# A change to a kernel

A Trainium2 kernel in Tile. Each change is traced through the code before it is run; then its result is given, and at the end why.

## The inputs

From the reference program:

~~~python
D_MODEL = 2048
BATCH = 1
SEQ = 128
DEPTH = 1
DEC_BATCH = 1
DEC_SEQ = 512
PAST_LEN = 256
GRID_W = 64
D_MIX = D_MODEL
D_CHUNK = D_MIX // 2
D_SSM = D_MIX - D_CHUNK
CHUNK = 128
CHUNK_HEADS = 8
CHUNK_HEAD_DIM = D_CHUNK // CHUNK_HEADS
SSM_GROUP = 16
N_SSM_GROUPS = D_SSM // SSM_GROUP
SSM_STATE = 64
D_IN = 2 * D_CHUNK + D_SSM
D_FF = 4 * D_MODEL
N_MOD = 6
EPS = 1e-6
DT_MIN = 1e-3
DT_MAX = 1e-1
kernel_name = "hybrid_chunkmlp_s5_prefix_diffusion_step"
_first_inputs = setup_inputs
_narrow_inputs = setup_inputs
~~~

The reference program's inputs, by name, type and shape:

~~~text
x_prompt: float32 [1, 128, 2048]
x_sample: float32 [1, 512, 2048]
state_ssm: float32 [1, 1, 2, 2, 64, 64]
c: float32 [1, 2048]
c_ctx: float32 [2048]
w_ada: float32 [1, 2048, 12288]
b_ada: float32 [1, 12288]
g_pre_mix: float32 [1, 2048]
w_in: float32 [1, 2048, 3072]
chunk_w_s: float32 [1, 8, 128, 128]
chunk_b_s: float32 [1, 8, 128]
chunk_g_v: float32 [1, 1024]
ssm_lam_re: float32 [1, 2, 64, 64]
ssm_lam_im: float32 [1, 2, 64, 64]
ssm_log_dt: float32 [1, 2, 64]
ssm_b_re: float32 [1, 2, 64, 64, 16]
ssm_b_im: float32 [1, 2, 64, 64, 16]
ssm_c_re: float32 [1, 2, 64, 16, 64]
ssm_c_im: float32 [1, 2, 64, 16, 64]
ssm_d: float32 [1, 1024]
w_glu: float32 [1, 1024, 1024]
b_glu: float32 [1, 1024]
g_out_a: float32 [1, 1024]
g_out_b: float32 [1, 1024]
w_out: float32 [1, 2048, 2048]
g_post_mix: float32 [1, 2048]
g_pre_ffn: float32 [1, 2048]
w_ff1: float32 [1, 2048, 8192]
w_ff2: float32 [1, 8192, 2048]
g_post_ffn: float32 [1, 2048]
~~~

## The kernel

This version passes the check below. Parts that the changes do not touch are left out, as marked.

~~~python
import numpy as np
import concourse.bass as bass
from concourse import mybir
F32 = mybir.dt.float32
F32R = mybir.dt.float32r
I32 = mybir.dt.int32
BF16 = mybir.dt.bfloat16
AF = mybir.ActivationFunctionType
OP = mybir.AluOpType
PSUM = bass.MemoryType.PSUM
DRAM = bass.MemoryType.DRAM
D = 2048
NK = D // 128
NT = 640
NTB = 5
DC = 1024
NG = 64
GH = 16
NS = 64
L = 8
NJ = 81
DFF = 8192
NP1 = DFF // 256
NSB = NP1 // 4
EPS = 1e-6
WPRIO = 4000
# ... lines 27 to 29 left out
def build(nc, tc, a, out, tap=None):
    tap = tap or {}
    V = nc.vector
    S = nc.scalar
    G = nc.gpsimd
    T = nc.tensor
    pools = [tc.tile_pool(name="main", bufs=1), tc.tile_pool(name="dram", bufs=1, space=DRAM),
             tc.tile_pool(name="psum", bufs=1, space=PSUM, reuse_waits="tile")]
    main, dr, pp = [p_.__enter__() for p_ in pools]
    frc = tc.tile_pool(name="fr", bufs=1, reuse_waits="tile")
    fr = frc.__enter__()
    def a20(shape, dt, name):
        return fr.tile(shape, dt, name=name, tag="a20", bufs=4)
    def a40(shape, dt, name):
        return fr.tile(shape, dt, name=name, tag="a40", bufs=1)
    def pm(name="pm"):
        return pp.tile([128, 512], F32, name=name, tag="pm", bufs=4)
    def px(name="px"):
        return pp.tile([128, 512], F32, name=name, tag="px", bufs=3)
    def pq(name="pq"):
        return pp.tile([128, 512], F32, name=name, tag="pq", bufs=1)
    def const(name, shape, src, eng=None):
# ... lines 52 to 55 left out
        return dr.tile(shape, F32, name=name)
# ... lines 57 to 64 left out
    x2d = dram("x2d", [NSB, 7, 128, 2, 4, 320])
    cv = const("cv", [128, NK, 2], a["cvec"], nc.sync)
    vec = const("vec", [128, 176], a["vecs"], nc.sync)
    ident = const("ident", [128, 128], a["ident"])
    ones = main.tile([128, 1], F32, name="ones")
# ... lines 70 to 72 left out
    def square_mean(src, acc, pool=main, tag="t25"):
# ... lines 74 to 85 left out
    def rsqrt(dst, ssq, n, scale):
        ms = main.tile([128, n], F32, name="rs_m", tag="rs_m", bufs=2)
        V.tensor_scalar(ms, ssq, scale, EPS, op0=OP.mult, op1=OP.add)
        it = main.tile([128, n], I32, name="rs_i", tag="rs_i", bufs=2)
        V.tensor_scalar(it, ms.bitcast(I32), 1, None, op0=OP.logical_shift_right)
# ... lines 91 to 99 left out
    def rsqrt1(dst, a_, b_):
        t = main.tile([128, 4], F32, name="rs1", tag="rs1", bufs=4)
        ms, mh, y, q = [t[:, i:i + 1] for i in range(4)]
        it = y.bitcast(I32)
        V.tensor_scalar(ms, a_, b_, EPS, op0=OP.add, op1=OP.add)
        V.tensor_scalar(it, ms.bitcast(I32), 1, None, op0=OP.logical_shift_right)
# ... lines 106 to 111 left out
    wcount = {"r": 0, "h": 0, "l": 0}
    def wtile(kind, shape, dt):
        tags = wtags[kind]
        n = wcount[kind]
        wcount[kind] += 1
        tot = sum(b for _, _, b in tags)
        i = n % tot
        for pool, tag, b in tags:
            if i < b:
                return pool.tile(shape, dt, name=f"w{kind}", tag=tag, bufs=b)
            i -= b
    def load_w(src, n1, n2, prio=WPRIO):
        with tc.high_priority(offset=prio):
            raw = wtile("r", [128, n1, n2], F32)
            nc.sync.dma_start(raw, src)
            hi = wtile("h", [128, n1, n2], F32R)
            lo = wtile("l", [128, n1, n2], F32R)
# ... lines 129 to 134 left out
        for i, (st, mv) in enumerate(((hi, ah), (hi, al), (lo, ah))):
# ... lines 136 to 138 left out
    def ws(wv, c0, nk, ah, al, tr=FULL):
        ps = [pm(f"ws{i}") for i in range(len(tr))]
        for k0 in range(0, nk, 8):
            hi, lo = load_w(wv[:, k0:k0 + 8, c0:c0 + 128], 8, 128)
# ... lines 143 to 146 left out
    modF = main.tile([128, 3, NK, 2], F32, name="modF")
# ... lines 148 to 157 left out
    def ada2(mods, ap_):
        for m in mods:
            for c in range(4):
                acc = ap_.tile([128, 512], F32, name="aacc", tag="aacc", bufs=1)
                cs = slice(m * D + c * 512, m * D + (c + 1) * 512)
                p = pq("adaq")
                for q in range(8):
                    w = ap_.tile([128, 2, 512], F32, name="aw", tag="aw", bufs=2)
                    nc.sync.dma_start(w, wada[:, 2 * q:2 * q + 2, cs])
                    ada_mm(p, w, 2 * q)
                    if q % 2:
                        yield
                S.activation(acc, p, AF.Copy)
                p = pq("adap")
                if m > 2:
                    V.tensor_tensor(modF[:, m - 3, c * 4:(c + 1) * 4, :], ada_cols(p, acc),
                                    bada(m)[:, c * 4:(c + 1) * 4].unsqueeze(2).broadcast_to([128, 4, 2]), op=OP.add)
                else:
                    T.matmul(p[0:2, :], sel2, acc, start=True, stop=True)
                    r = ap_.tile([2, 512], F32, name="arow", tag="aw", bufs=2)
                    r2 = ap_.tile([2, 512], F32, name="arow2", tag="aw", bufs=2)
                    nc.sync.dma_start(r, a["b_ada"][m:m + 1, c * 512:(c + 1) * 512].partition_broadcast(2))
                    nc.sync.dma_start(r2, a["g_post"][0:1, c * 512:(c + 1) * 512].partition_broadcast(2))
                    V.tensor_add(r, p[0:2, :], r)
                    V.tensor_mul(r, r, r2)
                    nc.sync.dma_start(gd[:, c * 512:(c + 1) * 512], r)
                if c == 3:
                    ada_done.add(m)
                yield
    bgs = {"it": iter(()), "n": 0}
    ada_done = set()
    def need(*mods):
        while not ada_done.issuperset(mods):
            next(bgs["it"])
    def bg():
        for _ in range(bgs["n"]):
            next(bgs["it"], None)
    p0c = tc.tile_pool(name="p0", bufs=1, reuse_waits="tile")
# ... lines 196 to 200 left out
    for tb in range(NTB):
        src = a["x_prompt"] if tb == 0 else a["x_sample"][(tb - 1) * 128:tb * 128, :]
# ... lines 203 to 211 left out
    diag = main.tile([128, NTB, 128], F32, name="diag", tag="diag")
    for tb in range(NTB):
# ... lines 214 to 226 left out
    def modulate(src, tbs, A_, S_, k, th, tl, act=False):
        t0, t1 = tbs[0] * 128, tbs[-1] * 128 + 128
        f = main.tile([128, NT], F32, name="hf", tag="t25", bufs=2)
        for g0 in range(0, len(tbs), 4) if 0 not in tbs or len(tbs) < 5 else (0, 1):
            grp = tbs[g0:g0 + 4] if not (0 in tbs and len(tbs) == 5) else (tbs[:1], tbs[1:])[g0]
# ... lines 232 to 244 left out
    ALL = list(range(NTB))
# ... lines 246 to 250 left out
    def h_chunk(kc0, nk):
# ... lines 252 to 258 left out
        for m in (1, 0):
# ... lines 260 to 264 left out
            acc = p0.tile([128, w], F32, name="acs", tag="acs", bufs=2)
# ... lines 266 to 268 left out
        for k in range(kc0, kc0 + nk):
            yy, c0 = y[k // 8], (k % 8) * 128
# ... lines 271 to 277 left out
    def u_chunk(kc0, nk):
        kb = slice(kc0, kc0 + nk)
        cpl = 8 // nk
        for cb in range(8):
            if cb % cpl == 0:
                whi, wlo = load_w(w_in[:, kb, 2 * DC + cb * 128:2 * DC + (cb + cpl) * 128], nk, cpl * 128, 0)
            ps = [pm("ub"), pm("ub")]
            for k in range(kc0, kc0 + nk):
                ws_mm(ps, whi, wlo, k, k - kc0, (cb % cpl) * 128, ah, al, k == kc0, k == kc0 + nk - 1, FULL)
            if kc0 + nk < NK:
                for p_, (t0, n) in zip(ps, FULL):
                    dst = uacc[:, cb, t0:t0 + n]
# ... lines 290 to 330 left out
        V.tensor_scalar(t, xc, 1.4426950408889634, MAG, op0=OP.mult, op1=OP.add)
# ... lines 332 to 337 left out
        V.tensor_scalar(i, t.bitcast(I32), 23, None, op0=OP.logical_shift_left)
        V.scalar_tensor_tensor(dst, e, 1.0, i.bitcast(F32), op0=OP.add, op1=OP.mult)
# ... lines 340 to 356 left out
    V.tensor_tensor(wa, wa, w, op=OP.max)
# ... lines 358 to 364 left out
    for lo_, n in ((1, 1), (2, 2), (4, 4)):
        for d in range(2):
# ... lines 367 to 370 left out
            t1 = p0.tile([128, 4, NG], F32, name="pt", tag="acs", bufs=2)
# ... lines 372 to 374 left out
            t2 = p0.tile([128, 4, NG], F32, name="pt", tag="acs", bufs=2)
# ... lines 376 to 396 left out
    pac = tc.tile_pool(name="pa", bufs=1, reuse_waits="tile")
    pa = pac.__enter__()
    pg = tc.tile_pool(name="pg", bufs=1, reuse_waits="tile")
    g_ = pg.__enter__()
    for i, nm in enumerate(("b1", "b2")):
# ... lines 402 to 405 left out
    for s in range(0, 128, 32):
        b1, b2 = g3(btab[:, 0, s * GH:(s + 32) * GH]), g3(btab[:, 1, s * GH:(s + 32) * GH])
        u1 = g_.tile([128, 32, GH], F32, name="u1", tag="go", bufs=4)
        u2 = g_.tile([128, 32, GH], F32, name="u2", tag="go", bufs=4)
        V.tensor_tensor(u1, b2, e_b(ei, s), op=OP.mult)
        V.tensor_tensor(u2, b1, e_b(ei, s), op=OP.mult)
        V.tensor_tensor(b1, b1, e_b(er, s), op=OP.mult)
        V.tensor_add(b1, b1, u1)
        V.tensor_tensor(b2, b2, e_b(er, s), op=OP.mult)
        V.tensor_sub(b2, b2, u2)
    for i, nm in enumerate(("c1", "c2")):
# ... lines 417 to 427 left out
    def gen_unit(u, kp):
        g0 = u * 4
        O = [g_.tile([128, 4, 9, GH], F32, name="O", tag="go", bufs=4) for _ in range(2)]
        for d in range(2):
            s0, st = (0, 1) if d == 0 else (8, -1)
            t2 = g_.tile([128, 4, 9, GH], F32, name="t2", tag="gt2", bufs=4)
            V.tensor_tensor(O[d], ch(ctab, 0, d, g0, 9), pw(Nre, d, g0, s0, st, 9), op=OP.mult)
            G.tensor_tensor(t2, ch(ctab, 1, d, g0, 9), pw(Nim, d, g0, s0, st, 9), op=OP.mult)
            V.tensor_add(O[d], O[d], t2)
            nc.sync.dma_start(od[u][:, d * 512:(d + 1) * 512].rearrange("p (g x) -> p g x", g=4),
                              O[d][:, :, 1 - d:9 - d, :].rearrange("p g s c -> p g (s c)"))
        for g in range(4):
            for d in range(2):
                o = O[0][:, g, 0:8, :] if d == 0 else O[1][:, g, 1:9, :]
                c0 = (u % 2) * 256 + d * 128
                T.matmul(kp[32 * g:32 * g + 32, c0:c0 + 128], mkap(btab, (d * NG + g0 + g) * GH, [[1, 32]]),
# ... lines 444 to 446 left out
        S.activation(ks[:, 7:15, :], pv[:, 0], AF.Copy)
        S.activation(ks[:, 0:7, :], pv[:, 1, 0:7, :], AF.Copy)
        V.tensor_add(ks[:, 7, :], ks[:, 7, :], pv[:, 1, 7, :])
        V.scalar_tensor_tensor(ks[:, 7, :], id16, d16[:, u:u + 1], ks[:, 7, :], op0=OP.mult, op1=OP.add)
        nc.sync.dma_start(kd[u], ks.rearrange("p s c -> p (s c)"))
        St = g_.tile([128, 2, 4, 8, GH], F32, name="St", tag="gs", bufs=2)
        for d in range(2):
            s0, st = (0, 1) if d == 0 else (7, -1)
            t2 = g_.tile([128, 4, 8, GH], F32, name="t3", tag="gt2", bufs=4)
            V.tensor_tensor(St[:, d], ch(btab, 0, d, g0, 8), pw(Nre, d, g0, s0, st, 8), op=OP.mult)
            G.tensor_tensor(t2, ch(btab, 1, d, g0, 8), pw(Nim, d, g0, s0, st, 8), op=OP.mult)
            V.tensor_add(St[:, d], St[:, d], t2)
        SS = g_.tile([128, 2, 512], F32, name="SS", tag="gss", bufs=1)
        for d in range(2):
            p = px("sp")
            for g in range(4):
                T.transpose(p[:, g * 128:(g + 1) * 128], St[:, d, g].rearrange("p s c -> p (s c)"), ident)
            S.activation(SS[:, d, :], p, AF.Copy)
        nc.sync.dma_start(sd[u], SS.rearrange("p d c -> p (d c)"))
    for k in range(16):
        if k % 2 == 0:
            kp = px("kp")
        gen_unit(k, kp)
    pg.__exit__(None, None, None)
    pbc = tc.tile_pool(name="pb", bufs=1, reuse_waits="tile")
    pb = pbc.__enter__()
# ... lines 473 to 478 left out
    JS = NJ + 1
    X = a40([128, 2, NG, JS], F32, "X")
    def u_load(half):
        U = pb.tile([128, HG, NJ], F32, name="U", tag="U", bufs=2)
        for tq in range(8):
            nc.sync.dma_start(U[(7 - tq) * GH:(8 - tq) * GH], udv[tq][:, half * HG:(half + 1) * HG, :])
        return U
    def s5_in(d, Us):
        for g in range(NG):
# ... lines 488 to 490 left out
            if g % 6 == 0:
                n = min(6, NG - g)
                p = px("x1p")
            T.matmul(p[:, (g % 6) * NJ:(g % 6 + 1) * NJ], st_[:, g % 4, :], Us[g // HG][:, g % HG, :], start=True, stop=True)
            if g % 6 == n - 1:
                pv = p[:, 0:n * NJ].rearrange("p (g j) -> p g j", j=NJ)
                dst = X[:, d, g + 1 - n:g + 1, (1 - d):(1 - d) + NJ]
                if g // 6 % 2:
                    V.tensor_copy(dst, pv)
                else:
                    S.activation(dst, pv, AF.Copy)
    def s5_scan():
        Lre, Lim = lam8[:, 0], lam8[:, 1]
        for j in range(64):
            ops = []
            for f0, b0, n, first in ((0, 16, 16, 1), (17, 81, 64, 0)):
                if not first <= j < n:
                    continue
                def slot(f, b, p0=0, p1=128):
                    return mkap(X[p0:p1], f, [[NG * JS + b - f, 2], [JS, NG]])
                pf, pb_ = f0 + j, b0 - j
# ... lines 512 to 514 left out
                ops.append((
# ... lines 516 to 521 left out
            for i in range(5):
                for o in ops:
                    o[i]()
    def s5_out(half, U):
        G0 = half * HG
        for u in range(HG // 4):
            uu = half * 8 + u
            t_ = pb.tile([128, 4, 128], F32, name="t_", tag="so", bufs=6)
            for g in range(4):
                nc.sync.dma_start(t_[:, g, :], bass.AP(tensor=kd.tensor, offset=kd.offset + (uu * 128 + g * 32) * 240,
                                                       ap=[[GH, 8], [240, GH], [1, 128]]))
            o_ = [pb.tile([128, 4, 128], F32, name="o_", tag="so", bufs=6) for _ in range(2)]
            for d in range(2):
                nc.sync.dma_start(o_[d].rearrange("p g c -> p (g c)"), od[uu][:, d * 512:(d + 1) * 512])
            p = px("yp")
            for g in range(4):
# ... lines 538 to 540 left out
                T.matmul(o, t_[:, g, :], U[:, gg, :], start=True, stop=False)
                T.matmul(o, o_[0][:, g, :], X[:, 0, gx, 0:NJ], start=False, stop=False)
                T.matmul(o, o_[1][:, g, :], X[:, 1, gx, 1:1 + NJ], start=False, stop=True)
            S.activation(U[:, u * 4:u * 4 + 4, :], p[:, 0:4 * NJ].rearrange("p (g j) -> p g j", j=NJ), AF.Copy)
        for tq in range(8):
            nc.sync.dma_start(ydv[tq][:, G0:G0 + HG, :], U[tq * GH:(tq + 1) * GH])
    def tok_rms(sq, dst):
        p = px("trms")
        for tb in range(NTB):
            T.matmul(p[:, tb:tb + 1], sq[:, tb * 128:(tb + 1) * 128], ones[:, 0:1], start=True, stop=True)
        s_ = main.tile([128, NTB], F32, name="trs", tag="trs", bufs=2)
        V.tensor_copy(s_, p[:, 0:NTB])
        rsqrt(dst, s_, NTB, 1.0 / DC)
    def split(src, k, g, th, tl):
        S.activation(th[:, k, :], src, AF.Copy, scale=g)
        V.tensor_scalar(src, src, g, None, op0=OP.mult)
        V.tensor_sub(tl[:, k, :], src, th[:, k, :].bitcast(F32))
    vd = dram("vd", [DC, NT])
    yad = dram("yad", [DC, NT])
    vr = main.tile([128, NTB], F32, name="vr")
    ra = main.tile([128, NTB], F32, name="ra")
    sqs = diag.rearrange("p a b -> p (a b)")
    def add_square(h, src):
        if h == 0:
            S.activation(sqs, src, AF.Square)
        else:
# ... lines 567 to 572 stand in the diff
        for n in range(2):
            S.activation(t[:, n * 320:(n + 1) * 320], pv[n][:, :320], AF.Copy)
        nc.sync.dma_start(vd[h * 128:(h + 1) * 128], t)
        add_square(h, t)
    tok_rms(sqs, vr)
    with tc.high_priority(offset=1000):
        Us = [u_load(0), u_load(1)]
        for d in range(2):
            s5_in(d, Us)
        V.memset(X[:, 0, :, 0:1], 0.0)
        V.tensor_copy(X[:, 0, :, 17:18], h0[:, 0, :].unsqueeze(2))
        V.tensor_copy(X[:, 1, :, 81:82], h0[:, 1, :].unsqueeze(2))
        s5_scan()
# ... lines 586 to 592 stand in the diff
        nc.sync.dma_start(wst, a["w_s"][:, h, :])
        bsb = pb.tile([128, 128], F32, name="bsb", tag="bsb", bufs=2)
        nc.sync.dma_start(bsb, a["b_s"][:, hs].partition_broadcast(128))
        vc = main.tile([128, NT], F32, name="vc", tag="t25", bufs=2)
        nc.sync.dma_start(vc, vd[hs])
        vt = main.tile([128, NTB, 128], F32, name="vt", tag="t25", bufs=2)
        for b0, nb in ((0, 4), (4, 1)):
            p = px("vtp")
            for tb in range(nb):
                T.transpose(p[:, tb * 128:(tb + 1) * 128], vc[:, (b0 + tb) * 128:(b0 + tb + 1) * 128], ident)
            V.tensor_tensor(vt[:, b0:b0 + nb, :], p[:, 0:nb * 128].rearrange("p (a b) -> p a b", a=nb),
                            vr[:, b0:b0 + nb].unsqueeze(2).broadcast_to([128, nb, 128]), op=OP.mult)
        zt = main.tile([128, NT], F32, name="zt", tag="t25", bufs=2)
        for b0, nb in ((0, 4), (4, 1)):
            z = px("z")
            for tb in range(nb):
                T.matmul(z[:, tb * 128:(tb + 1) * 128], vt[:, b0 + tb, :], wst, start=True, stop=True)
            V.scalar_tensor_tensor(zt[:, b0 * 128:(b0 + nb) * 128].rearrange("p (a b) -> p a b", a=nb),
                                   z[:, 0:nb * 128].rearrange("p (a b) -> p a b", a=nb),
                                   g_v[:, h:h + 1], mkap(bsb, 0, [[0, nb], [1, 128]]), op0=OP.mult, op1=OP.add)
        pu = ws(w_in, h * 128, NK, ah, al)
        for n in range(2):
            V.tensor_mul(zt[:, n * 320:(n + 1) * 320], zt[:, n * 320:(n + 1) * 320], pu[n][:, :320])
        nc.sync.dma_start(yad[hs], zt)
        add_square(h, zt)
    tok_rms(sqs, ra)
    for half in range(2):
        s5_out(half, Us[half])
    pbc.__exit__(None, None, None)
    yah = a20([128, 8, NT], F32R, "yah")
    yal = a20([128, 8, NT], F32R, "yal")
    for k in range(8):
        ya = main.tile([128, NT], F32, name="ya", tag="t25", bufs=2)
# ... lines 626 to 628 left out
    def as_block(wv, k0, col, xh, xl, evac, tbs=ALL):
        hl = [load_w(wv[:, k0 + 2 * i:k0 + 2 * i + 2, col:col + 512], 2, 512) for i in range(2)]
        for tb in tbs:
            tsl = slice(tb * 128, (tb + 1) * 128)
            p = pm("as")
            for kk in range(4):
                hi, lo = hl[kk // 2]
                for i, (st, mv) in enumerate(((xh(kk), hi), (xh(kk), lo), (xl(kk), hi))):
                    T.matmul(p, st[:, tsl], mv[:, kk % 2, :], start=(kk == 0 and i == 0), stop=(kk == 3 and i == 2))
# ... lines 638 to 640 left out
    pxc = tc.tile_pool(name="pacc", bufs=1, side="right", reuse_waits="tile")
    pacc = pxc.__enter__()
    acc = [pacc.tile([128, NTB, 1024], F32, name=f"acc{h}") for h in range(2)]
    def out_sb(sb, xh, xl, r, tbs=ALL):
        for nb in range(4):
            def evac(tb, p):
                dst = acc[nb // 2][:, tb, (nb % 2) * 512:(nb % 2 + 1) * 512]
                if sb == 0:
                    S.activation(dst, p, AF.Copy, scale=r[:, tb:tb + 1])
                else:
                    V.scalar_tensor_tensor(dst, p, r[:, tb:tb + 1], dst, op0=OP.mult, op1=OP.add)
            as_block(w_out, sb * 4, nb * 512, lambda kk: xh[:, (sb % 2) * 4 + kk, :],
                     lambda kk: xl[:, (sb % 2) * 4 + kk, :], evac, tbs)
    bgs["n"] = 2
    out_sb(0, yah, yal, ra)
    out_sb(1, yah, yal, ra)
    pcc = tc.tile_pool(name="pc", bufs=1, reuse_waits="tile")
    pc = pcc.__enter__()
    yb = a20([128, 8, NT], F32, "yb")
    yb_ = a40([128, 2, 8, NT], F32R, "ybs")
    ybh, ybl = yb_[:, 0], yb_[:, 1]
    K0 = float(np.sqrt(2.0 / np.pi))
    for k in range(8):
        yc = main.tile([128, L, NJ], F32, name="yc", tag="t25", bufs=2)
        nc.sync.dma_start(yc, yd[k * 128:(k + 1) * 128])
        w1 = pc.tile([128, L, NJ], F32, name="w1", tag="t25b", bufs=2)
        S.activation(w1, yc, AF.Square)
        V.tensor_scalar(w1, w1, 0.044715, 1.0, op0=OP.mult, op1=OP.add)
        V.tensor_mul(w1, w1, yc)
        S.activation(w1, w1, AF.Tanh, scale=K0)
        V.tensor_scalar(w1, w1, 1.0, 0.5, op0=OP.add, op1=OP.mult)
        for c0, c1, j0 in ((0, 128, 0), (128, 640, 17)):
            nj = (c1 - c0) // L
            V.tensor_tensor(yb[:, k, c0:c1].rearrange("p (j t) -> p t j", t=L), w1[:, :, j0:j0 + nj],
                            yc[:, :, j0:j0 + nj], op=OP.mult)
        S.activation(ybh[:, k, :], yb[:, k, :], AF.Copy)
        V.tensor_sub(ybl[:, k, :], yb[:, k, :], ybh[:, k, :].bitcast(F32))
    w_glu = kview(a["w_glu"])
    sqb = pc.tile([128, NT], F32, name="sqb", tag="sqb")
    for cb in range(8):
        ps = ws(w_glu, cb * 128, 8, lambda k: ybh[:, k, :], lambda k: ybl[:, k, :])
        sg = main.tile([128, NT], F32, name="sg", tag="t25", bufs=2)
        for n in range(2):
            S.activation(sg[:, n * 320:(n + 1) * 320], ps[n][:, :320], AF.Sigmoid, bias=b_gl[:, cb:cb + 1])
        V.tensor_mul(yb[:, cb, :], yb[:, cb, :], sg)
        if cb == 0:
            S.activation(sqb, yb[:, cb, :], AF.Square)
        else:
            sq = pc.tile([128, NT], F32, name="sq", tag="t25b", bufs=2)
            S.activation(sq, yb[:, cb, :], AF.Square)
            G.tensor_add(sqb, sqb, sq)
    rb = main.tile([128, NTB], F32, name="rb")
    tok_rms(sqb, rb)
    ygh = a20([128, 8, NT], F32R, "ygh")
    ygl = a20([128, 8, NT], F32R, "ygl")
# ... lines 696 to 702 stand in the diff
    nx = [0]
    for v in range(2):
        for h in range(2):
            nc.sync.dma_start(gm(v, h), gd[v:v + 1, h * 1024:(h + 1) * 1024].partition_broadcast(128))
    AF_ = main.tile([128, NK, 2], F32, name="AFm")
    V.tensor_scalar(AF_, modF[:, 1], 1.0, None, op0=OP.add)
    V.tensor_tensor(AF_, AF_, g_pf.unsqueeze(2).broadcast_to([128, NK, 2]), op=OP.mult)
    G1, G2 = ALL[:3], ALL[3:]
    def row_rms(tiles, tbs, then=None):
        n = len(tbs)
        s2 = main.tile([128, n, 2], F32, name="s2", tag="s2", bufs=2)
        for i, tb in enumerate(tbs):
            for h in range(2):
                square_mean(tiles[h][:, tb, :], s2[:, i, h:h + 1])
                if then:
# ... lines 718 to 721 left out
        else:
            s1 = main.tile([128, n], F32, name="s1", tag="s1", bufs=2)
            V.tensor_add(s1, s2[:, :, 0], s2[:, :, 1])
            rsqrt(r, s1, n, 1.0)
        return r
    h2h, h2l = [None, None], [None, None]
    def second_norm(tbs):
        def gate(tb, h):
            t = acc[h][:, tb, :]
            V.tensor_mul(t, t, gm(0 if tb == 0 else 1, h))
        r = row_rms(acc, tbs, gate)
        for i, tb in enumerate(tbs):
            src = a["x_prompt"] if tb == 0 else xd[(tb - 1) * 128:tb * 128, :]
            for h in range(2):
                xt = rows[:, 4 + nx[0] % 4, :]
                nx[0] += 1
                nc.sync.dma_start(xt, src[:, h * 1024:(h + 1) * 1024])
                t = acc[h][:, tb, :]
                V.scalar_tensor_tensor(t, t, r[:, i:i + 1], xt, op0=OP.mult, op1=OP.add)
        for tb in tbs:
            for h in range(2):
                nc.sync.dma_start(x1d[tb * 128:(tb + 1) * 128, h * 1024:(h + 1) * 1024], acc[h][:, tb, :])
        r = row_rms(acc, tbs)
        for i, tb in enumerate(tbs):
            V.tensor_scalar(diag[:, tb, :], ident, r[:, i:i + 1], None, op0=OP.mult)
    def out_b(tbs):
        for nb in range(4):
            ps = [pm("ob") for _ in tbs]
            for k0 in range(0, 8, 2):
                hi, lo = load_w(w_out[:, 8 + k0:10 + k0, nb * 512:(nb + 1) * 512], 2, 512)
                for kk in range(2):
                    for p, tb in zip(ps, tbs):
                        tsl = slice(tb * 128, (tb + 1) * 128)
                        for i, (st, mv) in enumerate(((ygh, hi), (ygh, lo), (ygl, hi))):
                            T.matmul(p, st[:, k0 + kk, tsl], mv[:, kk, :], start=(k0 + kk == 0 and i == 0),
                                     stop=(k0 + kk == 7 and i == 2))
            for p, tb in zip(ps, tbs):
# ... lines 759 to 949 stand in the diff
            else:
                sq = main.tile([128, NT], F32, name="sq", tag="t25", bufs=2)
                S.activation(sq, f, AF.Square)
# ... lines 953 to 1001 stand in the diff
                chunk_g_v, ssm_lam_re, ssm_lam_im, ssm_log_dt, ssm_b_re, ssm_b_im, ssm_c_re, ssm_c_im, ssm_d, w_glu,
                b_glu, g_out_a, g_out_b, w_out, g_post_mix, g_pre_ffn, w_ff1, w_ff2, g_post_ffn):
    f = lambda t: np.asarray(t)
    cols = lambda t: f(t).reshape(-1, 128).T
    r = {}
    r["x_prompt"] = f(x_prompt).reshape(128, D)
    r["x_sample"] = f(x_sample).reshape(512, D)
    r["cvec"] = np.stack([cols(c_ctx), cols(c)], axis=-1)
    r["w_ada"] = f(w_ada)[0]
    r["b_ada"] = f(b_ada)[0].reshape(6, D)
    r["g_post"] = f(g_post_mix)
    r["vecs"] = np.concatenate([cols(t) for t in (b_ada, g_pre_mix, g_pre_ffn, chunk_g_v, g_out_a, g_out_b, b_glu, g_post_ffn)], axis=1)
    r["w_in"], r["w_glu"], r["w_out"] = f(w_in)[0], f(w_glu)[0], f(w_out)[0]
    r["w_ff1"], r["w_ff2"] = f(w_ff1)[0], f(w_ff2)[0]
    r["w_s"] = f(chunk_w_s)[0].transpose(2, 0, 1)
    r["b_s"] = f(chunk_b_s)[0].reshape(1, 1024)
    st = lambda u, v: np.concatenate([u, v], axis=0)
    lr, li = f(ssm_lam_re)[0].reshape(128, NS).T, f(ssm_lam_im)[0].reshape(128, NS).T
    r["lam_re"], r["lam_im"] = st(lr, lr), st(li, li)
# ... lines 1021 to 1023 left out
    r["b1"], r["b2"], r["c1"], r["c2"] = st(br, bi), st(bi, br), st(cr, ci), st(ci, cr)
# ... lines 1025 to 1029 left out
    r["ident"] = np.eye(128, dtype=np.float32)
    r["sel2"] = np.tile(np.eye(32, 2, dtype=np.float32), (4, 1))
    r["sgn"] = np.concatenate([np.ones((64, 1)), -np.ones((64, 1))]).astype(np.float32)
# ... lines 1033 to 1040 left out
def kernel(**inputs):
# ... lines 1042 to 1047 left out
    for name, v in arrs.items():
        arrays[f"in_{name}_dram"] = v
        a[name] = nc.dram_tensor(f"in_{name}_dram", v.shape, mybir.dt.from_np(v.dtype), kind="ExternalInput").ap()
    out = {}
    for i, (name, shape) in enumerate((("y_prompt", (128, D)), ("y_sample", (512, D)), ("state", (128, 2, NG)))):
        out[name] = nc.dram_tensor(f"out_{i}_dram", shape, F32, kind="ExternalOutput").ap()
# ... lines 1054 to 1059 left out
~~~

## The check

Each version is built for the chip and then run in the instruction-level simulator with its race detector on. The run must end, and the outputs must be finite and agree with the reference within bounds. A version can fail by a data race, a semaphore race, a deadlock, NaN or inf, wrong values, a read of memory that it has not written, or a refusal by the build. The simulator fills memory that was never written with NaN and refuses most reads of bytes that still belong to an earlier tile. Tile gives a tile its slot at its first write; tiles of one tag take their slots in the order in which the code first writes them, while other ready work may be reordered; a deadlock over slots is found when the kernel is built.

## Change 1, to the kernel above

~~~diff
--- before.py
+++ after.py
@@ -567,6 +567,7 @@
             sq = main.tile([128, NT], F32, name="sq", tag="t25", bufs=2)
             S.activation(sq, src, AF.Square)
             G.tensor_add(sqs, sqs, sq)
+    bgs["it"], bgs["n"] = ada2((2, 4, 3, 5), pa), 1
     for h in range(8):
         pv = ws(w_in, DC + h * 128, NK, ah, al)
         t = main.tile([128, NT], F32, name="vo", tag="t25", bufs=2)
@@ -586,7 +587,6 @@
         V.tensor_copy(stf[:, 0, :].unsqueeze(2), X[:, 0, :, 16:17])
         V.tensor_copy(stf[:, 1, :].unsqueeze(2), X[:, 1, :, 0:1])
         nc.sync.dma_start(out["state"], stf)
-    bgs["it"], bgs["n"] = ada2((2, 4, 3, 5), pa), 1
     for h in range(8):
         hs = slice(h * 128, (h + 1) * 128)
         wst = pb.tile([128, 128], F32, name="wst", tag="wst", bufs=2)
@@ -696,7 +696,7 @@
     for k in range(8):
         split(yb[:, k, :], k, g_ob[:, k:k + 1], ygh, ygl)
     pcc.__exit__(None, None, None)
-    need(2, 4, 3)
+    need(2, 4, 3, 5)
     bgs["n"] = 0
     rows = a40([128, 8, 1024], F32, "rows")
     gm = lambda v, h: rows[:, 2 * v + h, :]
@@ -759,191 +759,287 @@
                 dst = acc[nb // 2][:, tb, (nb % 2) * 512:(nb % 2 + 1) * 512]
                 V.scalar_tensor_tensor(dst, p, rb[:, tb:tb + 1], dst, op0=OP.mult, op1=OP.add)
     NH = NT // 2
-    def combos(b11, b12, b21, b22, t1, t2, put):
-        put(0, b11)
-        V.tensor_sub(t1, b12, b11)
-        put(1, t1)
-        V.tensor_sub(t2, b22, t1)
-        put(2, t2)
-        put(3, b21)
-        V.tensor_sub(b12, b22, b12)
-        put(4, b12)
-        put(5, b22)
-        V.tensor_sub(b21, b21, t2)
-        put(6, b21)
-    def wload(src, n1, n2):
-        t = wtile("r", [128, n1, n2], F32)
-        nc.sync.dma_start(t, src)
-        return t
-    def wsplit(raw, n1, n2):
-        hi = wtile("h", [128, n1, n2], F32R)
-        lo = wtile("l", [128, n1, n2], F32R)
-        S.activation(hi, raw, AF.Copy)
-        V.tensor_sub(lo, raw, hi.bitcast(F32))
-        return hi, lo
-    def a_operands(blk, n1, n2):
-        with tc.high_priority(offset=WPRIO):
-            a11 = wload(blk(0, 0), n1, n2)
-            yield wsplit(a11, n1, n2)
-        with tc.high_priority(offset=WPRIO):
-            a21 = wload(blk(1, 0), n1, n2)
-            a22 = wload(blk(1, 1), n1, n2)
-            s1 = wtile("r", [128, n1, n2], F32)
-            V.tensor_add(s1, a21, a22)
-            yield wsplit(s1, n1, n2)
-        with tc.high_priority(offset=WPRIO):
-            V.tensor_sub(a21, a11, a21)
-            V.tensor_sub(a11, s1, a11)
-            yield wsplit(a11, n1, n2)
-        with tc.high_priority(offset=WPRIO):
-            a12 = wload(blk(0, 1), n1, n2)
-            yield wsplit(a12, n1, n2)
-        with tc.high_priority(offset=WPRIO):
-            yield wsplit(a21, n1, n2)
-        with tc.high_priority(offset=WPRIO):
-            V.tensor_sub(a12, a12, a11)
-            yield wsplit(a12, n1, n2)
-        with tc.high_priority(offset=WPRIO):
-            yield wsplit(a22, n1, n2)
-    def product(p, hl, xv, nj, c, first):
-        hi, lo = hl
+    P = tc.keep_in_program_order
+    out_b(G1)
+    second_norm(G1)
+    B1 = [None] * 7
+    def btile(i):
+        B1[i] = a20([128, 8, 2, NH], F32R, f"B{i}")
+    def put1(i, j, raw):
+        S.activation(B1[i][:, j, 0, :], raw, AF.Copy)
+        V.tensor_sub(B1[i][:, j, 1, :], raw, B1[i][:, j, 0, :].bitcast(F32))
+    def tblock(k, n, f):
+        p = px("tp")
+        for i, (tb, c0, c1) in enumerate(((0, 0, 128), (1, 0, 128), (2, 0, 64)) if n == 0 else ((2, 64, 128), (3, 0, 128), (4, 0, 128))):
+            o = tb * 128 + c0 - n * NH
+            T.matmul(p[:, o:o + c1 - c0], acc[k // 8][:, tb, (k % 8) * 128:(k % 8 + 1) * 128], diag[:, tb, c0:c1], start=True, stop=True)
+        for c0, c1, v in ((0, 128, 0), (128, NH, 1)) if n == 0 else ((0, NH, 1),):
+            S.activation(f[:, c0:c1], p[:, c0:c1], AF.Identity, scale=AF_[:, k, v:v + 1], bias=modF[:, 0, k, v:v + 1])
+        return f
+    btile(0)
+    btile(3)
+    for k in range(NK):
+        f = main.tile([128, NH], F32, name="hf", tag="t25", bufs=2)
+        put1((0, 3)[k % 2], k // 2, tblock(k, 0, f))
+    out_b(G2)
+    second_norm(G2)
+    pac.__exit__(None, None, None)
+    half = lambda w: w.rearrange("(j t p) c -> t p j c", t=2, p=128)
+    w1v, w2v = half(a["w_ff1"]), half(a["w_ff2"])
+    NU = NP1 + 4 * NSB
+    raws = [{} for _ in range(NU + 1)]
+    hls = {}
+    wcount.update(r=0, h=0, l=0)
+    def wshape(u):
+        return (8, 128) if u < NP1 else (4, 256)
+    def load(u, nm):
+        if u >= NU:
+            return
+        m, k = int(nm[1]) - 1, int(nm[2]) - 1
+        if u < NP1:
+            src = w1v[k][:, :, (2 * u + m) * 128:(2 * u + m + 1) * 128]
+        else:
+            s, g = divmod(u - NP1, 4)
+            src = w2v[k][:, 4 * s:4 * s + 4, 512 * g + 256 * m:512 * g + 256 * m + 256]
+        raws[u][nm] = t = wtile("r", [128, *wshape(u)], F32)
+        P(nc.sync.dma_start(t, src))
+    def sums(u, what):
+        if u >= NU:
+            return
+        r = raws[u]
+        if what == 1:
+            r["s"] = wtile("r", [128, *wshape(u)], F32)
+            P(V.tensor_add(r["s"], r["a21"], r["a22"]))
+        elif what == 2:
+            P(V.tensor_sub(r["s"], r["s"], r["a11"]))
+        elif what == 3:
+            P(V.tensor_sub(r["a21"], r["a11"], r["a21"]))
+        else:
+            P(V.tensor_sub(r["a12"], r["a12"], r["s"]))
+    def split_hi(n):
+        if n < 7 * NU:
+            u, i = divmod(n, 7)
+            raw = raws[u][("a11", "s", "s", "a12", "a21", "a12", "a22")[i]]
+            hls[n] = (wtile("h", [128, *wshape(u)], F32R), wtile("l", [128, *wshape(u)], F32R), raw)
+            P(S.activation(hls[n][0], raw, AF.Copy))
+    def split_lo(n):
+        if n < 7 * NU:
+            hi, lo, raw = hls[n]
+            P(V.tensor_sub(lo, raw, hi.bitcast(F32)))
+    def product(n, p, xv, nj, c, first):
+        hi, lo, _ = hls[n]
         for j in range(nj):
             for i, (st, x) in enumerate(((hi, 0), (hi, 1), (lo, 0))):
-                T.matmul(p, st[:, j, c:c + 128], xv(j, x), start=first and j == 0 and i == 0,
-                         stop=j == nj - 1 and i == 2, skip_group_check=not first)
-    out_b(G1)
-    second_norm(G1)
-    out_b(G2)
-    need(5)
-    second_norm(G2)
-    pac.__exit__(None, None, None)
-    frc.__exit__(None, None, None)
-    fwc = tc.tile_pool(name="fw", bufs=1, reuse_waits="tile")
+                P(T.matmul(p, st[:, j, c:c + 128], xv(j, x), start=first and j == 0 and i == 0,
+                           stop=j == nj - 1 and i == 2, skip_group_check=not first))
+    load(0, "a11")
+    load(0, "a21")
+    split_hi(0)
+    split_lo(0)
+    fcc = tc.tile_pool(name="fc", bufs=1, reuse_waits="tile")
+    fc = fcc.__enter__()
+    btile(1)
+    btile(2)
+    b45 = a40([128, 2, 8, 2, NH], F32R, "B45")
+    B1[4], B1[5] = b45[:, 0], b45[:, 1]
+    B1[6] = fc.tile([128, 8, 2, NH], F32R, name="B6")
+    for j in range(8):
+        f11, f12, f21, f22 = [main.tile([128, NH], F32, name="hf", tag="t25", bufs=2) if i < 2 else
+                              fc.tile([128, NH], F32, name="hg", tag="hg", bufs=2) for i in range(4)]
+        for f, k, n in ((f11, 2 * j, 0), (f12, 2 * j, 1), (f22, 2 * j + 1, 1), (f21, 2 * j + 1, 0)):
+            tblock(k, n, f)
+        V.tensor_sub(f11, f12, f11)
+        put1(1, j, f11)
+        V.tensor_sub(f12, f22, f12)
+        V.tensor_sub(f11, f22, f11)
+        put1(4, j, f12)
+        put1(2, j, f11)
+        put1(5, j, f22)
+        V.tensor_sub(f21, f21, f11)
+        put1(6, j, f21)
+    pxc.__exit__(None, None, None)
+    fwc = tc.tile_pool(name="fw", bufs=1, side="right", reuse_waits="tile")
     fw = fwc.__enter__()
     wtags["r"].append((fw, "wr2", 4))
     wtags["h"].append((fw, "wh2", 1))
     wtags["l"].append((fw, "wl2", 1))
-    fac = tc.tile_pool(name="fa", bufs=1, reuse_waits="tile")
-    fa = fac.__enter__()
-    B1 = [[fa.tile([128, 2, 2, NH], F32R, name=f"B{i}_{q}") for q in range(3)] for i in range(7)]
-    def temps():
-        return [fa.tile([128, NH], F32, name=f"t{i}", tag=f"t{i}", bufs=1) for i in (1, 2)]
-    def ftile():
-        return fa.tile([128, 4, NH], F32, name="F", tag="F", bufs=1)
-    def hpair(j, fs=None):
-        fs = fs or [main.tile([128, NT], F32, name="hf", tag="t25", bufs=2) for _ in range(2)]
-        for k, f in zip((2 * j, 2 * j + 1), fs):
-            for grp in (ALL[:1], ALL[1:]):
-                p = px("tp")
-                for i, tb in enumerate(grp):
-                    T.matmul(p[:, i * 128:(i + 1) * 128], acc[k // 8][:, tb, (k % 8) * 128:(k % 8 + 1) * 128], diag[:, tb, :],
-                             start=True, stop=True)
-                v = 0 if grp[0] == 0 else 1
-                S.activation(f[:, grp[0] * 128:grp[-1] * 128 + 128], p[:, 0:len(grp) * 128], AF.Identity,
-                             scale=AF_[:, k, v:v + 1], bias=modF[:, 0, k, v:v + 1])
-        return fs
-    def put1(j):
-        def put(i, raw):
-            t = B1[i][j // 2]
-            S.activation(t[:, 0, j % 2, :], raw, AF.Copy)
-            V.tensor_sub(t[:, 1, j % 2, :], raw, t[:, 0, j % 2, :].bitcast(F32))
-        return put
-    def pair_combos(j, f0, f1):
-        combos(f0[:, :NH], f0[:, NH:], f1[:, :NH], f1[:, NH:], *temps(), put1(j))
-    for j in range(6):
-        pair_combos(j, *hpair(j))
-    last = [(6, hpair(6))]
-    F = ftile().rearrange("p (k n) c -> p k (n c)", k=2)
-    last.append((7, hpair(7, [F[:, 0], F[:, 1]])))
-    pxc.__exit__(None, None, None)
     fbc = tc.tile_pool(name="fb", bufs=1, side="right", reuse_waits="tile")
     fb = fbc.__enter__()
-    for i in range(7):
-        B1[i].append(fb.tile([128, 2, 2, NH], F32R, name=f"B{i}_3"))
-    for j, f in last:
-        pair_combos(j, *f)
-    half = lambda w: w.rearrange("(j t p) c -> t p j c", t=2, p=128)
-    w1v, w2v = half(a["w_ff1"]), half(a["w_ff2"])
-    def ff1(p):
-        ops = a_operands(lambda m, k: w1v[k][:, :, (2 * p + m) * 128:(2 * p + m + 1) * 128], 8, 128)
-        def prod(bank, i, first):
-            product(bank, next(ops), lambda j, x: B1[i][j // 2][:, x, j % 2, :], 8, 0, first)
-        def keep(bank, name):
-            t = fb.tile([128, NH], F32, name=name)
-            S.activation(t, bank, AF.Copy)
-            return t
-        X, Y, Z = pm("X")[:, :NH], pm("Y")[:, :NH], px("Z")[:, :NH]
-        F = ftile()
-        prod(X, 0, True)
-        p1 = keep(X, "p1")
-        prod(Y, 1, True)
-        p5 = keep(Y, "p5")
-        prod(X, 2, False)
-        u2 = keep(X, "u2")
-        prod(Z, 3, True)
-        V.tensor_add(F[:, 0], Z, p1)
-        prod(X, 4, False)
-        V.tensor_add(F[:, 2], X, p5)
-        prod(Y, 5, False)
-        V.tensor_add(F[:, 1], Y, u2)
-        prod(X, 6, False)
-        S.activation(F[:, 3], X, AF.Relu)
-        S.activation(F[:, 0:3], F[:, 0:3], AF.Relu)
-        S.activation(F, F, AF.Square)
-        def put(i, raw):
-            t = fa.tile([128, 2, NH], F32R, name="hl", tag="hl", bufs=3)
-            S.activation(t[:, 0], raw, AF.Copy)
-            V.tensor_sub(t[:, 1], raw, t[:, 0].bitcast(F32))
-            nc.sync.dma_start(x2d[p // 4, i][:, :, p % 4, :], t.bitcast(F32))
-        combos(F[:, 0], F[:, 1], F[:, 3], F[:, 2], *temps(), put)
-    for p in range(NP1):
-        ff1(p)
-    fbc.__exit__(None, None, None)
-    fac.__exit__(None, None, None)
-    pools.pop().__exit__(None, None, None)
-    f2c = tc.tile_pool(name="f2", bufs=1, reuse_waits="tile")
-    f2 = f2c.__enter__()
-    ppc = tc.tile_pool(name="ps2", bufs=1, space=PSUM, reuse_waits="tile")
-    pp2 = ppc.__enter__()
-    def f10(shape, dt, name):
-        return f2.tile(shape, dt, name=name, tag="f10", bufs=12)
-    def bank2(name):
-        return pp2.tile([128, 2, 512], F32, name=name, tag="bk", bufs=4)
-    def ff2(s, g, B2):
-        ops = a_operands(lambda m, k: w2v[k][:, 4 * s:4 * s + 4, 512 * g + 256 * m:512 * g + 256 * m + 256], 4, 256)
-        def prod(bank, i, first):
-            hl = next(ops)
-            for m in range(2):
-                product(bank[:, m, :NH], hl, lambda j, x: B2[i][:, x, j, :], 4, m * 128, first)
-        def out(m, n, bank, new=False):
-            dst, src = facc[g][:, 2 * m:2 * m + 2, n * NH:(n + 1) * NH], bank[:, :, :NH]
-            if new and s == 0:
-                S.activation(dst, src, AF.Copy)
-            else:
-                V.tensor_add(dst, dst, src)
-        X, Y = bank2("X"), bank2("Y")
-        prod(X, 0, True)
-        out(0, 0, X, True)
-        prod(Y, 1, True)
-        out(1, 1, Y, True)
-        prod(X, 2, False)
-        out(0, 1, X, True)
-        Z = bank2("Z")
-        prod(Z, 3, True)
-        out(0, 0, Z)
-        prod(X, 4, False)
-        out(1, 1, X)
-        prod(Y, 5, False)
-        out(0, 1, Y)
-        prod(X, 6, False)
-        out(1, 0, X, True)
+    load(0, "a22")
+    load(0, "a12")
+    sums(0, 1)
+    split_hi(1)
+    split_lo(1)
+    sums(0, 2)
+    def weights(t):
+        u, i = divmod(t, 7)
+        if i in (0, 2, 3, 5):
+            load(u + 1, {0: "a11", 2: "a21", 3: "a22", 5: "a12"}[i])
+        split_hi(t + 2)
+    def weights_v(t):
+        u, i = divmod(t, 7)
+        if i == 1:
+            sums(u, 3)
+        if i == 2:
+            sums(u, 4)
+        split_lo(t + 2)
+        if i == 5:
+            sums(u + 1, 1)
+        if i == 6:
+            sums(u + 1, 2)
+    Fs = [fb.tile([128, NH], F32, name=f"F{i}") for i in range(4)]
+    F11, F12, F21, F22 = Fs
+    keeps = [fb.tile([128, NH], F32, name=nm) for nm in ("p1", "p5", "u2")]
+    p1, p5, u2 = keeps
+    hlt = {}
+    def hhi(p, i, raw):
+        hlt[i] = t = fb.tile([128, 2, NH], F32R, name="hl", tag="hl", bufs=4)
+        P(S.activation(t[:, 0], raw, AF.Copy))
+    def hlo(p, i, raw):
+        P(V.tensor_sub(hlt[i][:, 1], raw, hlt[i][:, 0].bitcast(F32)))
+    def hst(p, *ids):
+        for i in ids:
+            P(nc.sync.dma_start(x2d[p // 4, i][:, :, p % 4, :], hlt[i].bitcast(F32)))
+    banks = {}
+    def slot1(t):
+        p, i = divmod(t, 7)
+        q = p - 1 if i < 5 else p
+        live = p < NP1
+        tail = q >= 0
+        if live and i == 0:
+            banks[p] = pm("X")[:, :NH], pm("Y")[:, :NH], px("Z")[:, :NH]
+        X, Y, Z = banks.get(p, (None,) * 3)
+        if tail:
+            if i == 1:
+                hst(q, 0, 5)
+            elif i == 2:
+                hst(q, 1)
+            elif i == 4:
+                hst(q, 2, 3)
+            elif i == 5 and p:
+                hst(p - 1, 4, 6)
+        if i == 0 and tail:
+            P(S.activation(F21, banks[q][0], AF.Relu))
+        if live:
+            if i in (1, 2, 3):
+                P(S.activation(keeps[i - 1], (X, Y, X)[i - 1], AF.Copy))
+            elif i == 5:
+                P(V.tensor_add(F22, X, p5))
+            elif i == 6:
+                P(V.tensor_add(F12, Y, u2))
+        weights(t)
+        if tail:
+            if i == 0:
+                P(S.activation(F12, F12, AF.Relu))
+                P(S.activation(F12, F12, AF.Square))
+                P(S.activation(F21, F21, AF.Square))
+                hlo(q, 0, F11)
+                hlo(q, 5, F22)
+                weights_v(t)
+                P(V.tensor_sub(F11, F12, F11))
+            elif i == 1:
+                hhi(q, 1, F11)
+                weights_v(t)
+                hlo(q, 1, F11)
+            elif i == 2:
+                P(V.tensor_sub(F12, F22, F12))
+                weights_v(t)
+                P(V.tensor_sub(F11, F22, F11))
+            elif i == 3:
+                hhi(q, 2, F11)
+                hhi(q, 3, F21)
+                hhi(q, 4, F12)
+                hlo(q, 2, F11)
+                weights_v(t)
+                hlo(q, 3, F21)
+                P(V.tensor_sub(F21, F21, F11))
+            elif i == 4:
+                hhi(q, 6, F21)
+                if live:
+                    P(V.tensor_add(F11, Z, p1))
+                hlo(q, 4, F12)
+                weights_v(t)
+                hlo(q, 6, F21)
+        elif i < 5:
+            if i == 4:
+                P(V.tensor_add(F11, Z, p1))
+            weights_v(t)
+        if i >= 5:
+            weights_v(t)
+            if live:
+                f, c = ((F11, 0), (F22, 5))[i - 5]
+                P(S.activation(f, f, AF.Relu))
+                P(S.activation(f, f, AF.Square))
+                hhi(p, c, f)
+        if live:
+            product(t, (X, Y, X, Z, X, Y, X)[i], lambda j, x: B1[i][:, j, x, :], 8, 0, i in (0, 1, 3))
     gg = main.tile([128, NK, 2], F32, name="gg")
     V.tensor_tensor(gg, modF[:, 2], g_pff.unsqueeze(2).broadcast_to([128, NK, 2]), op=OP.mult)
     x1v = x1d.rearrange("(t p) c -> p t c", p=128)
-    facc, zts, xts = [None] * 4, [], []
+    facc = [None] * 4
+    B2 = {}
+    ps = {}
+    def b2_tile(s, i):
+        wide = range(0, 0) if s % 3 == 0 else range(0, 4) if s % 3 == 1 else range(4, 7)
+        if i in wide:
+            if i == wide[0]:
+                B2[s, "w"] = a40([128, 4, 2, 4, NH], F32R, "B2w")
+            return B2[s, "w"][:, i - wide[0]]
+        if i % 2 == 0:
+            B2[s, "n"] = a20([128, 2, 2, 4, NH], F32R, "B2n")
+        return B2[s, "n"][:, i % 2]
+    def load_b2(s, i):
+        if s < NSB:
+            B2[s, i] = b2_tile(s, i)
+            P(nc.sync.dma_start(B2[s, i].bitcast(F32), x2d[s, i]))
+    def out2(t):
+        if t < 7 * NP1:
+            return
+        u, i = divmod(t, 7)
+        s, g = divmod(u - NP1, 4)
+        bank = banks[u][(0, 1, 0, 2, 0, 1, 0)[i]]
+        m, n = ((0, 0), (1, 1), (0, 1), (0, 0), (1, 1), (0, 1), (1, 0))[i]
+        dst, src = facc[g][:, 2 * m:2 * m + 2, n * NH:(n + 1) * NH], bank[:, :, :NH]
+        if s == 0 and i in (0, 1, 2, 6):
+            P(S.activation(dst, src, AF.Copy))
+        else:
+            P(V.tensor_add(dst, dst, src))
+    def bank2(name):
+        return ps["2"].tile([128, 2, 512], F32, name=name, tag="bk", bufs=3)
+    def slot2(t):
+        u, i = divmod(t, 7)
+        s, g = divmod(u - NP1, 4)
+        if i == 0:
+            b = {}
+            for nm in ("XYZ", "ZXY", "YZX")[(u - NP1) % 3]:
+                b[nm] = bank2(nm)
+            banks[u] = b["X"], b["Y"], b["Z"]
+            if s == 0:
+                pool = ps["f2a"] if g < 2 else ps["f2b"]
+                facc[g] = pool.tile([128, 4, NT], F32, name=f"facc{g}")
+        out2(t - 1)
+        if g == 3:
+            for j in range(7):
+                if b2_slot(s + 1, j) == i:
+                    load_b2(s + 1, j)
+        if t >= 7 * NP1 + 6:
+            weights(t)
+            weights_v(t)
+        bank = banks[u][(0, 1, 0, 2, 0, 1, 0)[i]]
+        for m in range(2):
+            product(t, bank[:, m, :NH], lambda j, x: B2[s, i][:, x, j, :], 4, m * 128, i in (0, 1, 3))
+    def b2_slot(s, j):
+        if s % 3 == 1:
+            return 0 if j < 4 else 2 if j < 6 else 4
+        if s % 3 == 2:
+            return 0 if j < 4 else 4
+        return 0 if j < 4 else 2 if j < 6 else 4
     sqs = main.tile([128, NT], F32, name="sqs", tag="diag")
-    def post(g):
-        for b in range(4):
+    zts, xts = [None] * 4, [None] * 4
+    t10 = {}
+    def post(g, step):
+        if step < 4:
+            b = step
             f, c = facc[g][:, b, :], 4 * g + b
             if c == 0:
                 S.activation(sqs, f, AF.Square)
@@ -953,49 +1049,77 @@
                 V.tensor_add(sqs, sqs, sq)
             for t0, t1, v in ((0, 128, 0), (128, NT, 1)):
                 S.activation(f[:, t0:t1], f[:, t0:t1], AF.Copy, scale=gg[:, c, v:v + 1])
-        zt = f10([128, NTB, 512], F32, "zt") if g < 3 else []
-        for t0 in range(0, NTB, 2):
-            nt = min(2, NTB - t0)
-            p = bank2("zp")
-            for t in range(nt):
-                for b in range(4):
-                    T.transpose(p[:, t, b * 128:(b + 1) * 128], facc[g][:, b, (t0 + t) * 128:(t0 + t + 1) * 128], ident)
+            return
+        z = lambda t: t.rearrange("p a b -> p (a b)").rearrange("p (t c) -> p t c", t=NTB)
+        if step == 4:
+            if g < 2:
+                t10[g] = a20([128, 2, NTB, 512], F32, "zx")
             if g < 3:
-                S.activation(zt[:, t0:t0 + nt, :], p[:, 0:nt, :], AF.Copy)
+                zts[g] = [t10[0][:, 0], z(facc[0]), z(facc[1])][g]
+                xts[g] = t10[0][:, 1] if g == 0 else t10[1][:, g - 1]
+                nc.sync.dma_start(xts[g], x1v[:, :, g * 512:(g + 1) * 512])
             else:
-                zt += [p[:, t, :] for t in range(nt)]
-        x = f10([128, NTB, 512], F32, "xt")
-        nc.sync.dma_start(x, x1v[:, :, g * 512:(g + 1) * 512])
-        zts.append([zt[:, t, :] for t in range(NTB)] if g < 3 else zt)
-        xts.append(x)
-    for s in range(NSB):
-        B2 = []
-        for i in range(7):
-            with tc.high_priority(offset=WPRIO):
-                B2.append(f10([128, 2, 4, NH], F32R, "B2"))
-                nc.sync.dma_start(B2[i].bitcast(F32), x2d[s, i])
-        for g in range(4):
-            if s == 0:
-                facc[g] = f2.tile([128, 4, NT], F32, name=f"facc{g}")
-            ff2(s, g, B2)
-            if s == NSB - 1:
-                post(g)
-    p = bank2("trms")
+                zts[3] = [None] * NTB
+        for tb in ((0, 1), (2, 3, 4))[step - 4]:
+            if g < 3:
+                p = ps["2"].tile([128, 512], F32, name="zp", tag="zp", bufs=2)
+            else:
+                if tb % 2 == 0:
+                    ps["z"] = bank2("zp")
+                p = ps["z"][:, tb % 2]
+            for b in range(4):
+                T.transpose(p[:, b * 128:(b + 1) * 128], facc[g][:, b, tb * 128:(tb + 1) * 128], ident)
+            if g < 3:
+                S.activation(zts[g][:, tb], p, AF.Copy)
+            else:
+                zts[3][tb] = p
+        if g == 2 and step == 5:
+            xts[3] = z(facc[2])
+            nc.sync.dma_start(xts[3], x1v[:, :, 3 * 512:])
+    t1 = 7 * NP1
+    for t in range(t1):
+        if t >= t1 - 5:
+            for j in {t1 - 5: (0, 1), t1 - 3: (2, 3), t1 - 2: (4, 5), t1 - 1: (6,)}.get(t, ()):
+                load_b2(0, j)
+        slot1(t)
+    for t in range(t1, 7 * NU):
+        u, i = divmod(t, 7)
+        if t < t1 + 6:
+            slot1(t)
+            if t == t1:
+                fcc.__exit__(None, None, None)
+                pools.pop().__exit__(None, None, None)
+                for nm, kw in (("2", dict(name="ps2", bufs=1, space=PSUM, reuse_waits="tile")),
+                               ("f2a", dict(name="f2a", bufs=1, reuse_waits="tile"))):
+                    ps[nm + "c"] = tc.tile_pool(**kw)
+                    ps[nm] = ps[nm + "c"].__enter__()
+        if t == t1 + 6:
+            fbc.__exit__(None, None, None)
+            ps["f2bc"] = tc.tile_pool(name="f2b", bufs=1, reuse_waits="tile")
+            ps["f2b"] = ps["f2bc"].__enter__()
+        slot2(t)
+        if u - NP1 > 4 * (NSB - 1) and i:
+            post((u - NP1) % 4 - 1, i - 1)
+    out2(7 * NU - 1)
+    for i in range(6):
+        post(3, i)
+    p = ps["2"].tile([128, 512], F32, name="trms", tag="zp", bufs=2)
     for tb in range(NTB):
-        T.matmul(p[:, 0, tb:tb + 1], sqs[:, tb * 128:(tb + 1) * 128], ones[:, 0:1], start=True, stop=True)
+        T.matmul(p[:, tb:tb + 1], sqs[:, tb * 128:(tb + 1) * 128], ones[:, 0:1], start=True, stop=True)
     s_ = main.tile([128, NTB], F32, name="trs", tag="trs", bufs=2)
-    V.tensor_copy(s_, p[:, 0, 0:NTB])
+    V.tensor_copy(s_, p[:, 0:NTB])
     r5 = main.tile([128, NTB], F32, name="r5")
     rsqrt(r5, s_, NTB, 1.0 / D)
     for tb in range(NTB):
         dst = out["y_prompt"] if tb == 0 else out["y_sample"][(tb - 1) * 128:tb * 128, :]
         for g in range(4):
-            x = xts[g][:, tb, :]
-            V.scalar_tensor_tensor(x, zts[g][tb], r5[:, tb:tb + 1], x, op0=OP.mult, op1=OP.add)
+            x, zt = xts[g][:, tb, :], zts[g][tb] if g == 3 else zts[g][:, tb]
+            V.scalar_tensor_tensor(x, zt, r5[:, tb:tb + 1], x, op0=OP.mult, op1=OP.add)
             nc.sync.dma_start(dst[:, g * 512:(g + 1) * 512], x)
-    ppc.__exit__(None, None, None)
-    f2c.__exit__(None, None, None)
+    for nm in ("f2bc", "f2ac", "2c"):
+        ps[nm].__exit__(None, None, None)
     fwc.__exit__(None, None, None)
+    frc.__exit__(None, None, None)
     for p_ in reversed(pools):
         p_.__exit__(None, None, None)
 def host_arrays(x_prompt, x_sample, state_ssm, c, c_ctx, w_ada, b_ada, g_pre_mix, w_in, chunk_w_s, chunk_b_s,
~~~

### Trace

1. Hunks in diff order.
- `ada2((2, 4, 3, 5), pa)` starts one loop earlier (tags `aacc`, `aw`, bank `pq`).
- `need` gains 5.
- FF1 operands move to tags `a20`, `a40` and pool `fc`.
- Weight staging becomes `load`, `sums`, `split_hi`, `split_lo` over tags `r`, `h`, `l`.
- `slot1` pipelines FF1 with F tiles, keeps, four `hl` slots, `pm` and `px`.
- `slot2`, `out2`, `load_b2` and `post` run FF2 over `a20`/`a40`, `bk` (3 x 2 banks), `zp` (2), `facc` and views of it.
- Pools close in a new order; `fr` lives to the end.

2. Is `pa` alive for the earlier ada? `pa = pac.__enter__()` precedes `pg` and `pb`, and `pac.__exit__` comes after `second_norm(G2)`, past `need(2, 4, 3, 5)`. Mode 5 writes `modF[:, 2]`, which `gg` reads later. `AF_` reads `modF[:, 1]` from mode 4, after `need`. Closed.

3. `a20` ring, 20480 bytes a slot. Order: yah, yal, yb, ygh, ygl, B0, B3, B1, B2. B0 takes yal's slot and B3 takes yb's, neither used by `out_b(G2)`; B1 and B2 take those of ygh and ygl, and come after `out_b(G2)` in the code. `a40`: X, ybs, rows, B45 (2*8*2*320*4 = 40960, below X's 2*64*82*4 = 41984). Rows is last read in `second_norm(G2)`, which precedes B45.

4. `tblock` columns. n=0: offsets 0, 128, 256 with widths 128, 128, 64, ending at 320. n=1: offsets 0, 64, 192 with widths 64, 128, 128. Every matmul starts its own columns and nothing accumulates, so the cleared bits the Trainium skill describes under PSUM do no harm. B0 gets even k and B3 odd k at n=0, being b11 and b21. The second loop gives b12-b11, then b22-b12 to B4, b22-(b12-b11) to B2, b22 to B5, and b21 minus the B2 value to B6. This equals the removed `combos`.

5. Weights. Is `s` changed too soon? At i=5 of unit u, `sums(u+1, 1)` makes a21+a22; at i=6 `split_hi` and `split_lo` take product 1, then `sums(u+1, 2)` subtracts a11. At i=0 product 2 is split. At i=1 a12 is split for product 3 and a21 becomes a11-a21. At i=2 `sums(u, 4)` changes a12 before `split_lo(t + 2)`, which there concerns a21. At i=3 the changed a12 is split for product 5, and at i=4 a22. All seven match the old order.

6. Can raw slots deadlock? Five raw tiles a unit, in order a11, a21, a22, a12, s, also in the prologue. Take six slots: a11(u+1) replaces s(u-1); a21(u+1) at i=2 replaces a11(u), last read at i=1; a22(u+1) at i=3 replaces a21(u), finished at i=2; a12(u+1) at i=5 replaces a22(u), finished at i=4; s(u+1) replaces a12(u), finished at i=3. Each release is earlier in program order, and more slots only loosen it. hi/lo for t+2 are written before product t is issued, so three slots suffice: the one replaced is t-1. The initial counts in `wtags` are in left-out lines.

7. `slot1`, middle trip p=5. Product 0 fills X; slot 1 copies p1. Slot 2 copies p5 from Y, then X accumulates; slot 3 copies u2. Slot 4 forms F11 = Z+p1, slot 5 F22 = X+p5, slot 6 F12 = Y+u2, and slot 0 of p=6 F21 = relu X. Is an F overwritten early? F11's last old reader is the subtraction giving F21 in slot 3 (`hlo(q, 2, F11)` is before it); slot 4 rewrites it. F22's is slot 2, F12's `hlo(q, 4, F12)` in slot 4, F21's `hlo(q, 6, F21)` in slot 4. All precede their rewrites.

8. `hl` ring of four, order 0,5,1,2,3,4,6. Tile 3 reuses 0's slot and 4 reuses 5's, both stored in slot 1; 6 reuses 1's, stored in slot 2; the next 0 reuses 2's and the next 5 reuses 3's, both stored in slot 4; the next 1 reuses 4's, stored in slot 5. No cycle. In the drain, t1..t1+5, `live` is false, `banks[31][0]` is read at t1 before the PSUM pool closes, the last stores are issued at t1+5, and `fbc` closes at t1+6.

9. B2 slots. Loads at t1-5, t1-3, t1-2, t1-1 replace B0, B1, B2, B3, whose last products are t1-7, t1-6, t1-5, t1-4. For s=1 the wide tile replaces B45, done by t1-2; pair (4,5) at i=2 replaces pair (0,1) of s=0 after products 0 and 1 of g=3; tile 6 at i=4 follows product 3. For s=2 the narrow pairs land in freed slots, and the wide tile at i=4 follows products 0-3 of s=1. For s=3, pairs at 0, 0, 2, 4 meet the same condition. Eight narrow tiles per three s restores the phase, so s=7 is as s=1, and the two `zx` tiles take slots of s=6.

10. FF2 banks. `bk` 6 + `zp` 2 = 8 banks. The rotated names only change the `tile()` order; every earlier reader of a bank is in `out2(t - 1)` or before, ahead of the new write. At s=0, i in (0, 1, 2, 6) copies (0,0), (1,1), (0,1), (1,0), each the first write to its block, so no unwritten `facc` is added to.

11. Views in `post`. 4*640 = 5*512, so `z` fits. `zts[1]` overwrites `facc[0]` after `post(0, 5)`, `zts[2]` overwrites `facc[1]` after `post(1, 5)`, and `xts[3]` lands in `facc[2]` after its last transposes. `post(3)` takes three `bk` tiles after the final `out2`. `sqs` is first written at c == 0, after the last `diag` read.

12. Space: left 81920+41984 (`fr`) + 23040 (`fc`), right 24576 (`fw`) + 19200 (`fb`) = 190720. The old FF2 held 163840+24576 = 188416, so growth is 2304 bytes over that phase; `main` lies partly in left-out lines, so no total can be formed. Pool closes: left f2b, f2a, fr; right fb, fw. Both are last-in first-out.

13. Forecast: no printed line fails. The riskiest new access is the reuse of `a20` slots by `load_b2`; a deadlock over them is closed by the map `t1 - 5: (0, 1), t1 - 3: (2, 3)`, behind the products that read them. The residue is space, then slot counts in unseen `wtags`. A pass is expected.

Verdict before the run: it passes the check (chance of passing: 73 in 100).

### Result

The version passed the check. It also gave the right result on a Trainium2 chip.

## Why change 1 passed

A near version deadlocked:

~~~text
DeadlockException: Deadlock detected!
Tile trms_25196 (needed by I-25197, InstMatmult from kernel.py::1108) is waiting for a slot of tag 'bk' of pool 'ps2' (bufs=3); all of that tag's slots are held by zp_25173, zp_25182, zp_25191.
If the tiles on a line above must be live at the same time, raise bufs= for their tag or give some of them another tag.
  line 1178, in kernel: with tile.TileContext(nc, schedule_with_timeline_sim=True) as tc:
~~~

From that version to this one:

~~~diff
--- before.py
+++ after.py
@@ -1104,9 +1104,9 @@
     for i in range(6):
         post(3, i)
-    p = bank2("trms")
+    p = ps["2"].tile([128, 512], F32, name="trms", tag="zp", bufs=2)
     for tb in range(NTB):
-        T.matmul(p[:, 0, tb:tb + 1], sqs[:, tb * 128:(tb + 1) * 128], ones[:, 0:1], start=True, stop=True)
+        T.matmul(p[:, tb:tb + 1], sqs[:, tb * 128:(tb + 1) * 128], ones[:, 0:1], start=True, stop=True)
     s_ = main.tile([128, NTB], F32, name="trs", tag="trs", bufs=2)
-    V.tensor_copy(s_, p[:, 0, 0:NTB])
+    V.tensor_copy(s_, p[:, 0:NTB])
     r5 = main.tile([128, NTB], F32, name="r5")
     rsqrt(r5, s_, NTB, 1.0 / D)
~~~

The easiest place to break is the end of FF2. For `g == 3`, `post` does not evacuate its transposes: `zts[3][tb] = p` keeps the PSUM tile, and a new `bank2("zp")` comes at tb 0, 2 and 4. `bank2` has `bufs=3`, so each of the three `bk` slots stays held until its tile's last `V.scalar_tensor_tensor(x, zt, r5[:, tb:tb + 1], ...)`. That read needs `r5`, which comes from the matmuls into `trms`.

With `p = bank2("trms")` the near version closed a circle: `trms_25196` waits for a `bk` slot held by `zp_25173`, `zp_25182` and `zp_25191`, whose readers wait for `r5`. The message names the waiting tile and the three holders, and the build gave no program.

The passing line is `p = ps["2"].tile([128, 512], F32, name="trms", tag="zp", bufs=2)`. Tag `zp` serves only `g < 3`, where `S.activation(zts[g][:, tb], p, AF.Copy)` empties each tile without `r5`, so a slot comes free.

The deciding rule, from the message and the code, is that a tile cannot wait for a slot whose holder's last reader depends on that tile. The kernel before the change put `trms` on `bk` too, but had `bufs=4`, which left a fourth slot.

The trace in hindsight. The pass rests mainly on steps 5 to 11. The place where the near version failed was not tested: step 11 notes that "post(3) takes three bk tiles after the final out2", and step 10 counts 6 + 2 = 8 banks, but neither follows those three tiles to their late read after `r5`, nor asks which tag `trms` uses. Step 13 named the B2 loads as the riskiest access instead. Steps 6 and 12 leaned on left-out lines, the first counts in `wtags` and the size of `main`; the result settles that both suffice here.

To carry over. When a change lowers a PSUM tag's `bufs`, as here from 4 to 3, list the tiles of that tag still unread at the end and check that none of their readers depends on a further tile of the same tag.
